# A change to a kernel

A Trainium2 kernel in raw Bass. Each change is traced through the code before it is run; then its result is given, and at the end why.

## The inputs

From the reference program:

~~~python
D_MODEL = 1024
BATCH = 1
SEQ = 512
DEPTH = 1
DEC_BATCH = 8
DEC_SEQ = 8
PAST_LEN = 2048
PAGE_SIZE = 128
SSM_WIDTH = D_MODEL // 2
SSM_GROUP = 16
SSM_GROUPS = SSM_WIDTH // SSM_GROUP
SSM_STATE = 64
DT_MIN = 0.001
DT_MAX = 0.1
SWA_HEADS = 8
SWA_KV_HEADS = 2
SWA_REP = SWA_HEADS // SWA_KV_HEADS
SWA_HEAD_DIM = 64
SWA_WIDTH = SWA_HEADS * SWA_HEAD_DIM
SWA_KV_WIDTH = SWA_KV_HEADS * SWA_HEAD_DIM
WINDOW = 128
REL_BUCKETS = 32
REL_MAX_DIST = 128
MEM_TOKENS = 256
MEM_HEADS = 4
MEM_HEAD_DIM = 128
MEM_WIDTH = MEM_HEADS * MEM_HEAD_DIM
N_BRANCHES = 3
IN_SPLITS = (SSM_WIDTH, SWA_WIDTH, SWA_KV_WIDTH, SWA_KV_WIDTH, MEM_WIDTH)
IN_COLS = sum(IN_SPLITS) + N_BRANCHES * D_MODEL
N_EXPERT_GROUPS = 4
EXPERTS_PER_GROUP = 8
N_EXPERTS = N_EXPERT_GROUPS * EXPERTS_PER_GROUP
TOP_K_IN_GROUP = 2
D_EXPERT = D_MODEL // 4
EPS = 1e-6
NEG_INF = -1e30
kernel_name = 'hybrid_s5_swa_sink_memx_hmoe_step'
~~~

The reference program's inputs, by name, type and shape:

~~~text
x_prompt: float32 [1, 512, 1024]
x_sample: float32 [8, 8, 1024]
cache_swa_k: float32 [1, 8, 128, 2, 64]
cache_swa_v: float32 [1, 8, 128, 2, 64]
state_ssm_re: float32 [1, 8, 32, 64]
state_ssm_im: float32 [1, 8, 32, 64]
cache_mem_k: float32 [1, 8, 256, 4, 128]
cache_mem_v: float32 [1, 8, 256, 4, 128]
mem_prompt: float32 [1, 256, 1024]
norm1_g: float32 [1, 1024]
w_in: float32 [1, 1024, 4864]
lam_re: float32 [1, 32, 64]
lam_im: float32 [1, 32, 64]
log_dt: float32 [1, 32]
bm_re: float32 [1, 32, 64, 16]
bm_im: float32 [1, 32, 64, 16]
cm_re: float32 [1, 32, 16, 64]
cm_im: float32 [1, 32, 16, 64]
d_skip: float32 [1, 512]
w_glu: float32 [1, 512, 512]
b_glu: float32 [1, 512]
sinks: float32 [1, 8]
rel_table: float32 [32, 8]
mem_norm_g: float32 [1, 1024]
w_mem_kv: float32 [1, 1024, 1024]
w_br_ssm: float32 [1, 512, 1024]
w_br_swa: float32 [1, 512, 1024]
w_br_mem: float32 [1, 512, 1024]
w_out: float32 [1, 1024, 1024]
norm2_g: float32 [1, 1024]
w_rg: float32 [1, 1024, 4]
b_rg: float32 [1, 4]
w_rexp: float32 [1, 1024, 32]
b_rexp: float32 [1, 32]
w_e_gate: float32 [1, 32, 1024, 256]
w_e_up: float32 [1, 32, 1024, 256]
w_e_down: float32 [1, 32, 256, 1024]
final_norm_g: float32 [1024]
~~~

## The kernel

This version passes the check below. Parts that the changes do not touch are left out, as marked.

~~~python
from contextlib import ExitStack
import concourse.bass as bass
from concourse import mybir
F32 = mybir.dt.float32
F32R = mybir.dt.float32r
U32 = mybir.dt.uint32
I32 = mybir.dt.int32
ALU = mybir.AluOpType
ACT = mybir.ActivationFunctionType
AX = mybir.AxisListType.X
P = 128
D = 1024
KT = D // P
NP_, NB, NQ = 512, 8, 8
T = NP_ + NB * NQ
TT = 5
ROWS = [128, 128, 128, 128, 64]
WROWS, WTOK = [64, 128, 128, 128, 128], [512, 0, 128, 256, 384]
TH = T // 2
# ... lines 20 to 27 left out
PAIRS = 2 * T
# ... lines 29 to 33 left out
WB = 2048
# ... lines 35 to 39 left out
O_W = 0
O_X = 8192
O_TH = 12800
O_Z = 17408
O_O = 19712
# ... lines 45 to 47 left out
O_UG = 26624
O_KT = 28928
O_KV = 29504
O_RS, O_EPS, O_KTS = 30784, 30800, 30816
O_ID = 31328
O_ONE = 31456
O_SM = 31584
O_PW = 32608
O_A = 34336
O_XH = O_A + 18688
# ... lines 58 to 65 left out
A_VT, A_Y, A_UC, A_TAIL = O_A, O_A + 4096, O_A + 8704, O_A + 12800
# ... lines 67 to 70 left out
A_ZERO = A_TAIL + 5184
# ... lines 72 to 74 left out
A_MK, A_MV = O_A, O_A + 2048
A_MKV, A_KMT, A_SB, A_SKT = O_A + 4096, O_A + 6144, O_A + 7168, O_A + 7444
A_SC, A_PT, A_BI, A_SV, A_SVN = O_A + 8532, O_A + 10580, O_A + 12628, O_A + 14676, O_A + 15700
A_QZ, A_QS, A_SEL = O_A + 16724, O_A + 17748, O_A + 18004
A_THG = O_A + 8704
O_QM = O_O + 2304
A_WG = [O_W + 2048, O_W + 4096, O_A + 4096, O_A + 6144, O_A + 10240]
A_OSH, A_OMH = O_Z, O_A + 10240
def x_high(kt, half):
# ... lines 84 to 91 stand in the diff
         ("p", 2): O_A + 4096, ("g", 6): O_A, ("g", 7): O_A + 2048, ("p", 3): O_A + 6144,
         ("w", 0): O_A, ("w", 1): O_A + 2048, ("w", 2): O_A + 4096, ("w", 3): O_A + 6144}
# ... lines 94 to 104 stand in the diff
    return (26368, 28672)[kt // 4] + kt % 4 * NB * NQ
def of_sums(whats):
    return [part for w in whats for part in ([w + (k,) for k in range(3)] if isinstance(w, tuple) and w[0] == "m" else [w])]
HIGHS, LOWS = of_sums(HIGHS), of_sums(LOWS)
M_X2 = O_X
M_X2T = O_X + 2048
M_G2, M_WR, M_BR, M_GT = O_TH, O_TH + 2048, O_TH + 2368, O_TH + 2408
M_R = O_TH + 2416
M_XG, M_XGT = O_X + 2048, 26624
# ... lines 114 to 158 left out
R_GX, R_GE, R_EP, R_EM, R_ED = _take(TT), _take(4 * TT), _take(32), _take(8 * TT), _take(TT)
R_EK, R_M, R_MC = _take(2 * TT), _take(32 * TT), _take(32 * TT)
R_MK = O_KT + 3 * NP_
R_TM = O_PW + 1024
R_SIDE = R_TM + 192
R_SEL = [O_X + 4096 + 128 * t for t in range(4)] + [R_SIDE]
# ... lines 165 to 169 left out
R_EV, R_TB = _take(256), _take(64)
# ... lines 171 to 173 left out
PICKED = {0: 2, 1: 1, **PE_TILES}
L_HI, L_LO, L_SEL, L_W = M_YO + 1024, M_XGT, M_XG + 1024, R_SS + 13
L_ONE, L_TMP = O_TH + 2048, R_TB + 32
L_OH = [R_SIDE + 128 * t for t in range(4)] + [R_SEL[3]]
# ... lines 178 to 187 stand in the diff
    n = len(UNITS)
    jobs += ["S0"]
    for i in range(n + 1):
        jobs += [f"S{i + 1}"] if i + 1 < n else pieces_at(i)[:1]
        jobs += [f"O{i - 1}"] if i >= 1 else []
        jobs += [f"R{i - 2}"] if i >= 2 and UNITS[i - 2][0] in ("ws", "ms") else []
        jobs += pieces_at(i) if i + 1 < n else pieces_at(i)[1:]
        jobs += [f"T{i}"] if i < n else []
    jobs += pieces_at(n + 1)
# ... lines 197 to 244 left out
def build(nc, small, ssm, h0, xT, x, memT, mem, wstream, wexp, bias, sbias, skT, sv, mkT, mv, cache_k, cache_v,
# ... lines 246 to 250 left out
    y_d = nc.dram_tensor("expert_rows", [PAIRS, D], F32)
    def regions(name, dtype):
        tensors = []
        with ExitStack() as stack:
            for i, (start, end) in enumerate(REGIONS):
                tensors.append(stack.enter_context(nc.sbuf_tensor(f"{name}{i}", [P, end - start], dtype)))
        return tensors
    sb, sr = regions("sb", F32), regions("sr", F32R)
    with ExitStack() as ctx:
        def sem(name):
            return ctx.enter_context(nc.semaphore(name))
# ... lines 262 to 268 left out
        def at(off, *dims, p0=0, pn=P):
            return view(sb, off, dims, p0, pn)
        def r32(off, n):
            return view(sr, off, ((1, n),))
        def pat(i, off, *dims, p0=0, pn=P):
            return bass.AP(ps[i], p0 * 1024 + off, [[1024, pn]] + [[s, n] for s, n in dims])
        ident = at(O_ID, (1, 128))
        ps_ready = sem("ps_ready")
# ... lines 277 to 279 left out
        w_used = sem("w_used")
# ... lines 281 to 285 left out
        x_sq, consts_set, gx_ready, xn_ready = sem("x_sq"), sem("consts_set"), sem("gx_ready"), sem("xn_ready")
        rs_ready, diag_ready = sem("rs_ready"), sem("diag_ready")
        u_sb, kv_sb, kT_sb, kts_sb, q_sb = (sem(n) for n in ("u_sb", "kv_sb", "kT_sb", "kts_sb", "q_sb"))
        u_out, kvs_out = sem("u_out"), sem("kvs_out")
        w0_ready = [sem(f"w0_ready{i}") for i in range(3)]
        ssm_act, ang_ready, par_ready, ssm_built = sem("ssm_act"), sem("ang_ready"), sem("par_ready"), sem("ssm_built")
        ks_sb, vt_sb, ug_sb = sem("ks_sb"), sem("vt_sb"), sem("ug_sb")
        scanned = sem("scanned")
# ... lines 294 to 305 left out
        hi_ready, lo_ready, sel0_ready = sem("hi_ready"), sem("lo_ready"), sem("sel0_ready")
        half_sb = sem("half_sb")
        t_ready, up_sb, root_ready = sem("t_ready"), sem("up_sb"), sem("root_ready")
# ... lines 309 to 318 left out
        cleared, slot_oh, slot_ps, y_half, y_hi, y_lo = (sem(n) for n in (
# ... lines 320 to 322 left out
        def pair(job):
            return J[job] % 4
        def filled(eng, job):
            eng.wait_ge(ps_ready, J[job] + 1)
# ... lines 327 to 336 left out
        class Chain:
# ... lines 338 to 344 left out
            def free(self, ins, job):
                self.do(ins, ps_free[pair(job)], free_count(job))
# ... lines 347 to 349 left out
        def _(sp):
# ... lines 351 to 357 left out
            sp.dma_start(at(O_W + WB, (1, WB)), wstream[1]).then_inc(w_ready[1], 16)
# ... lines 359 to 362 left out
            sp.dma_start(at(O_W + 2 * WB, (1, WB)), wstream[2]).then_inc(w_ready[2], 16)
            sp.dma_start(at(O_TH, (1, 2048)), ssm).then_inc(ld["ssm"], 16)
            sp.dma_start(at(O_W + 3 * WB, (1, WB)), wstream[3]).then_inc(w_ready[3], 16)
            data = RING
            for b in range(RING, NBLOCKS - 2):
                if not is_high_only(b):
                    sp.wait_ge(w_used, b + 1 - RING)
                    sp.dma_start(at(O_W + b % RING * WB, (1, WB)), wstream[data]).then_inc(w_ready[b % RING], 16)
                    data += 1
            for b in (NBLOCKS - 2, NBLOCKS - 1):
                sp.wait_ge(w_ready[b % RING], 16 * (loads_to(b) - 1))
                filled(sp, f"O{len(UNITS) - 1}" if b == NBLOCKS - 2 else last_piece(("g", 7)))
                sp.dma_start(at(raw_at(b), (1, WB)), wstream[data + b - (NBLOCKS - 2)]).then_inc(w_ready[b % RING], 16)
            def chunk(n, e):
                kind, i, h, x = CHUNKS[n]
                o = 4096 if kind == "d" else 2048 * h
                for off, dims, first, many in SLOTS_E[n % NSLOT]:
                    src = wexp[e, :, o + first:o + first + many]
                    if len(dims) == 2:
                        src = src.rearrange("p (a b) -> p a b", b=dims[1][1])
                    sp.dma_start(at(off, *dims), src).then_inc(ew_ready[n % NSLOT // 2], 16)
            def main_chunk(n):
                chunk(n, 2 * CHUNKS[n][1] + CHUNKS[n][3])
            sp.wait_ge(w_used, NBLOCKS - 5)
# ... lines 387 to 392 left out
            sp.wait_ge(w_used, NBLOCKS - 4)
# ... lines 394 to 404 left out
            sp.wait_ge(w_used, NBLOCKS - 2)
            for n in range(11, 15):
                main_chunk(n)
            sp.wait_ge(w_used, NBLOCKS)
# ... lines 409 to 415 left out
            def load_gain():
                sp.dma_start(at(M_GF, (1, D)), bass.AP(rows.tensor, rows.offset + D, [[0, P], [1, D]])).then_inc(ld["gf"], 16)
            def load_results():
                for t in range(TT):
                    R = WROWS[t]
                    for k in range(2):
                        sp.dma_start(at(A_WG[t] + k * D, (1, D), pn=R),
                                     y_d[k * T + WTOK[t]:k * T + WTOK[t] + R, :]).then_inc(ld_row[t], 16)
# ... lines 424 to 449 left out
        def _(pe):
            blocks_taken = [0]
            def take(job):
                if J[job] >= 4:
                    pe.wait_ge(ps_free[pair(job)], J[job] // 4)
            def weights():
                b = blocks_taken[0]
                blocks_taken[0] += 1
                if not is_high_only(b):
                    pe.wait_ge(w_ready[b % RING], 16 * loads_to(b))
                return raw_at(b)
            owed = []
            def signed(ins):
                if owed:
                    ins.then_inc(*owed.pop(0))
# ... lines 465 to 467 left out
            def three(out, w_hi, w_lo, x_hi, x_lo, start, stop, n=TH, steps=None):
                hi, lo = ((n, 1), (n, 1)) if steps is None else ((s, 2) for s in steps)
                x_hi, x_lo = view(sr, x_hi, (hi, (1, n))), view(sr, x_lo, (lo, (1, n)))
                mm(out, r32(w_hi, 128), x_hi, start=start, stop=False)
                mm(out, r32(w_hi, 128), x_lo, start=False, stop=False)
                return mm(out, r32(w_lo, 128), x_hi, start=False, stop=stop)
            def turn_tile(*a):
                return signed(nc.tensor.transpose(*a))
            def columns(job, w, wstep, src, kts):
                take(job)
# ... lines 478 to 485 stand in the diff
            def split_columns(job, w_hi, w):
                take(job)
                for half in range(2):
                    for kt in range(KT):
# ... lines 490 to 501 stand in the diff
                R = ROWS[t]
                for kt in range(kts):
                    last = mm(pat(pair(job), off, (1, n), pn=R), at(src + kt * srcw + t * 128, (1, R)),
                              at(w + kt * wstep, (1, n)), start=(kt == 0), stop=(kt == kts - 1))
                return last
            def sample_x(kt):
                return O_XG + kt * T + 512
            def side_by_side(job, rows_at, ws):
                for kt in range(KT):
                    if job == "w00":
                        pe.wait_ge(gate_used, 9 + kt)
                    for i, (w, n) in enumerate(ws):
                        last = mm(pat(pair(job), 0, (1, n), p0=64 * i, pn=64), at(rows_at(kt), (1, 64)),
                                  at(w + kt * 256, (1, n)), start=(kt == 0), stop=(kt == KT - 1))
                return last
            pe.wait_ge(consts_set, 2)
            for i in range(WARM):
                mm(pat(0, 0, (1, 256)), at(O_ONE, (1, 128)), at(O_ONE, (0, 2), (1, 128)), start=True, stop=True)
            wu = [O_W]
            for kt in range(KT):
# ... lines 522 to 524 left out
                if kt == 6:
                    weights()
                for t in range(4):
                    mm(pat(pair(f"u{t}"), 0, (1, 256)), at(O_XG + kt * T + t * 128, (1, 128)), at(O_W + kt * 256, (1, 256)),
                       start=(kt == 0), stop=(kt == KT - 1))
# ... lines 530 to 538 stand in the diff
                R = ROWS[t]
# ... lines 540 to 545 stand in the diff
                rows_of(f"kv{t}", 0, w, 256, 256, O_XG, t).then_inc(ps_ready, 1)
            take("kv4")
# ... lines 548 to 566 stand in the diff
                for n in range(4):
                    for j in range(4):
                        g = 16 * i + 4 * n + j
# ... lines 570 to 575 stand in the diff
                for n in range(8):
                    last = turn_tile(pat(pair(f"VT{i}"), n * 128, (1, 128)),
                                               at(O_O + (8 * i + n) * 128, (1, 128)), ident)
                last.then_inc(ps_ready, 1)
            for i in range(4):
                pe.wait_ge(up_sb, i + 1)
                take(f"U{i}")
                for n in range(8):
                    g = 8 * i + n
                    last = turn_tile(pat(pair(f"U{i}"), (n // 4) * 512 + (n % 4) * NC, (1, NC)),
                                               at(A_UP + i * 1024 + n * 128, (1, 128), pn=NC), at(O_ID, (1, NC), pn=NC))
                last.then_inc(ps_ready, 1)
            for i in range(4):
                pe.wait_ge(vt_sb, i + 1)
                pe.wait_ge(ug_sb, i + 1)
                take(f"B{i}")
                for n in range(8):
                    g = 8 * i + n
# ... lines 594 to 601 stand in the diff
            pe.wait_ge(ld["T"], 16 * L)
            pe.wait_ge(scanned, 1)
            for i in range(4):
                take(f"Y{i}")
                for n in range(8):
                    g = 8 * i + n
                    dst = pat(pair(f"Y{i}"), n * 128, (1, 128), pn=NC)
                    mm(dst, at(O_UG + g * NC, (1, NC)), at(A_VT + g * 128, (1, 128)), start=True, stop=False)
                    last = mm(dst, at(A_S + g, (G, NC)), at(A_Y + g * 144 + CH, (1, 128)), start=False, stop=True)
                last.then_inc(ps_ready, 1)
            for j in range(0, EARLY, 2):
                split_block([f"g{j}", f"g{j + 1}"])
            for i in range(4):
# ... lines 615 to 619 left out
                last.then_inc(ps_ready, 1)
            for i in range(4):
                w = weights()
                take(f"mm{i}")
                pe.wait_ge(lo_ready, LOWS.index(f"mm{i}") + 1)
# ... lines 625 to 629 left out
                last.then_inc(ps_ready, 1)
# ... lines 631 to 637 left out
            last.then_inc(ps_ready, 1)
            pe.wait_ge(z_sb, 4)
            w = weights()
            for m in range(4):
                columns(f"G{m}", w + m * 128, 512, O_Z, 4).then_inc(ps_ready, 1)
            owed.append((w_used, 1))
            def scores(n):
# ... lines 645 to 675 left out
                last.then_inc(ps_ready, 1)
            def turn(n):
# ... lines 678 to 695 left out
                last.then_inc(ps_ready, 1)
            def outputs(n):
# ... lines 698 to 734 left out
                last.then_inc(ps_ready, 1)
            def rotate(n):
                pe.wait_ge(sel_ready, SAMPLE.index(n) + 1)
# ... lines 738 to 740 left out
                last.then_inc(ps_ready, 1)
# ... lines 742 to 749 left out
            def piece(name):
# ... lines 751 to 756 left out
                if kind != "c":
                    pe.wait_ge(lo_ready, LOWS.index(blk) + 1)
# ... lines 759 to 769 left out
                else:
                    if name == "p0":
                        pe.wait_ge(lo_ready, LOWS.index("os") + 1)
                    if name == "p8":
                        pe.wait_ge(lo_ready, LOWS.index("om") + 1)
# ... lines 775 to 780 left out
                last.then_inc(ps_ready, 1)
# ... lines 782 to 807 left out
            def turn_norm(t):
# ... lines 809 to 814 left out
                last.then_inc(ps_ready, 1)
            def logits(t):
# ... lines 817 to 824 left out
                last.then_inc(ps_ready, 1)
            def ranks(t):
# ... lines 827 to 833 left out
                last.then_inc(ps_ready, 1)
            def table(t):
# ... lines 836 to 844 left out
                last.then_inc(ps_ready, 1)
            w_out = [None] * 4
            for b in (0, 2):
                w_out[b], w_out[b + 1] = weights(), weights()
                take(f"w{b}0")
                side_by_side(f"w{b}0", sample_at, [(w_out[b], 256), (w_out[b + 1], 256)]).then_inc(ps_ready, 1)
            for b in range(4):
                job = f"w{b}1"
                take(job)
                pe.wait_ge(lo_ready, LOWS.index(("w", b)) + 1)
# ... lines 855 to 857 left out
                last.then_inc(ps_ready, 1)
# ... lines 859 to 863 left out
            for t in range(2, TT):
                for b in (0, 2):
# ... lines 866 to 873 left out
                    last.then_inc(ps_ready, 1)
# ... lines 875 to 880 left out
            def first_rows(t):
# ... lines 882 to 891 left out
                if t in (0, 3):
                    last.then_inc(ps_ready, 1)
# ... lines 894 to 904 left out
            mm(pat(pair("cnt"), 0, (1, 32)), at(O_ONE, (1, 128)), at(R_MC + (TT - 1) * 32, (1, 32)),
               start=True, stop=True).then_inc(ps_ready, 1)
# ... lines 907 to 1045 left out
        def _(act):
            c = Chain(act, act_step)
            fn = nc.scalar.activation
            act.dma_start(at(O_SM + S_IN, (1, N_SMALL)), small).then_inc(ld["small"], 16)
# ... lines 1050 to 1053 left out
            act.dma_start(at(O_ID, (1, 128)), const[:, 0:128]).then_inc(ld["const"], 16)
            act.wait_ge(ld["small"], 16)
            fn(at(O_SM + S_T, (1, 32)), at(O_SM + S_LD, (1, 32)), ACT.Exp).then_inc(ssm_act, 1)
            act.wait_ge(ang_ready, 1)
            fn(at(O_SM + S_T + 32, (1, 32)), at(O_SM + S_T + 64, (1, 32)), ACT.Exp).then_inc(ssm_act, 1)
            fn(at(O_SM + S_T + 96, (1, 64)), at(O_SM + S_T + 160, (1, 64)), ACT.Sin).then_inc(ssm_act, 1)
            act.wait_ge(consts_set, 2)
# ... lines 1061 to 1066 left out
            fn(at(O_RS, (1, TT)), at(O_RS, (1, TT)), ACT.Sqrt, scale=1.0 / D, bias=at(O_EPS, (1, 1))).then_inc(root_ready, 1)
# ... lines 1068 to 1072 left out
            def copy_sides(job, dst, n, to):
                filled(act, job)
                for i in range(2):
                    ins = fn(at(dst + i * n, (1, n), pn=64), pat(pair(job), 0, (1, n), p0=64 * i, pn=64), ACT.Copy,
                             scale=at(O_RS + 4, (1, 1), p0=64 * i, pn=64))
# ... lines 1078 to 1082 left out
            def high_x(part):
                dst, src, n = X_PARTS[part]
                fn(r32(dst, n), at(O_X + src, (1, n)), ACT.Copy).then_inc(hi_ready, 1)
            def early_high(b):
                act.wait_ge(w_ready[b % RING], 16 * loads_to(b))
                fn(r32(EARLY_HI[b], WB), at(raw_at(b), (1, WB)), ACT.Copy).then_inc(hi_ready, 1)
            act.wait_ge(rs_ready, 1)
            for t in range(TT - 1):
# ... lines 1091 to 1105 stand in the diff
                    copy_out("kT", at(O_KT, (1, T)), pat(pair("kT"), 0, (1, T)), kT_sb)
                    for side in range(2):
# ... lines 1108 to 1139 stand in the diff
                         pat(p, 0, (128, 8), (CH, L), (1, CH), pn=NC), yc_sb)
            def early_gate(j):
                job = f"g{j}"
                filled(act, job)
                c.free(fn(at(O_UG + j * T, (TH, 2), (1, TH)), pat(pair(job), 0, (512, 2), (1, TH)), ACT.Tanh, scale=0.5), job)
            for i in range(4):
# ... lines 1146 to 1148 left out
                fn(at(A_GL + (i % 2) * 1024, (1, 1024), pn=NC), at(A_GL + (i % 2) * 1024, (1, 1024), pn=NC), ACT.Tanh,
                   scale=0.7978845608028654).then_inc(gelu_th, 1)
            def high_weights(block):
                b = block_index(block)
                act.wait_ge(w_ready[b % RING], 16 * loads_to(b))
                if block == ("g", 2):
                    act.wait_ge(w_used, b + 2 - RING)
                fn(r32(high_at(block), 2048), at(raw_at(b), (1, WB)), ACT.Copy).then_inc(hi_ready, 1)
            def high_memory(i):
                b = MEM_BLOCK + i
                act.wait_ge(w_ready[b % RING], 16 * loads_to(b))
                fn(r32(A_MMH[i], WB), at(raw_at(b), (1, WB)), ACT.Copy).then_inc(hi_ready, 1)
            early_gate(1)
# ... lines 1162 to 1168 stand in the diff
            act.sem_inc(gate_sb, EARLY)
            for i in range(4):
                filled(act, f"Z{i}")
                for half in range(2):
                    ins = fn(at(O_Z + i * T + half * 4, (1, 4), (L, NC)), pat(pair(f"Z{i}"), half * 512, (NC, 4), (1, NC)),
                             ACT.Copy, scale=0.5)
                    if half:
                        c.free(ins, f"Z{i}")
                    else:
# ... lines 1178 to 1183 stand in the diff
                fn(at(A_MKV, (1, D)), at(A_MV + t * D, (1, D)), ACT.Square, accum_out=at(O_RS + 8 + t, (1, 1))).then_inc(memsq, 1)
            filled(act, "mm0")
            high_memory(2)
            act.wait_ge(memsq, 2)
            fn(at(O_RS + 8, (1, 2)), at(O_RS + 8, (1, 2)), ACT.Sqrt, scale=1.0 / D, bias=at(O_EPS, (1, 1))).then_inc(root_ready, 1)
            act.wait_ge(rs_ready, 2)
            for i in range(4):
                filled(act, f"mm{i}")
                c.do(fn(at(A_MKV + i * 256, (1, 256)), pat(pair(f"mm{i}"), 0, (1, 256)), ACT.Copy, scale=at(O_RS + 8, (1, 1))))
                copy_out(f"mm{i}", at(A_MKV + 1024 + i * 256, (1, 256)), pat(pair(f"mm{i}"), 512, (1, 256)), mkv_sb,
                         scale=at(O_RS + 9, (1, 1)))
# ... lines 1195 to 1277 left out
            def high(dst, src, n):
                fn(r32(dst, n), at(src, (1, n)), ACT.Copy).then_inc(hi_ready, 1)
            def high_sum(d):
                act.wait_ge(gate_used, 9 + d)
                for tiles in SUM_PARTS:
                    src = O_TH + d * T + WTOK[tiles[0]]
# ... lines 1284 to 1288 left out
                    ins.then_inc(hi_ready, 1)
# ... lines 1290 to 1356 left out
            for t in range(TT):
# ... lines 1358 to 1371 left out
                fn(ss, ss, ACT.Sqrt, scale=1.0 / D, bias=at(O_EPS, (1, 1), pn=R)).then_inc(rt_ready, 1)
# ... lines 1373 to 1375 left out
            fn(last, last, ACT.Copy, scale=at(R_SS + 4, (1, 1), pn=WROWS[4])).then_inc(x2_ready, 1)
# ... lines 1377 to 1405 left out
            for half in range(2):
                act.wait_ge(*((y_ps, NPAIR) if half else (y_half, 1)))
                fn(r32(L_HI + half * 512, 512), pat(3, half * 512, (1, 512)), ACT.Copy, scale=at(L_W, (1, 1))).then_inc(y_hi, 1)
# ... lines 1409 to 1411 left out
            for t in range(TT):
# ... lines 1413 to 1417 left out
                fn(ss, ss, ACT.Sqrt, scale=1.0 / D, bias=at(O_EPS, (1, 1), pn=R)).then_inc(rootf, 1)
        @block.vector
        def _(dve):
# ... lines 1421 to 1428 left out
            v.memset(at(O_RS, (1, 16)), 1.0).then_inc(consts_set, 1)
            dve.wait_ge(consts_set, 1)
            op(v.memset(at(O_EPS, (1, 1)), EPS))
            v.memset(at(O_ONE, (1, 128)), 1.0).then_inc(consts_set, 1)
            v.memset(at(A_ZERO, (1, 512)), 0.0).then_inc(consts_set, 1)
# ... lines 1434 to 1496 left out
            filled(dve, "rsb")
            for kt in range(KT):
                ins = v.tensor_tensor(at(O_X + kt * T, (1, T)), at(O_XG + kt * T, (1, T)), pat(pair("rsb"), 0, (1, T)), ALU.mult)
                if kt < KT - 1:
                    c.do(ins, xn_ready)
# ... lines 1502 to 1507 stand in the diff
            bst = O_TH + 2048
            def g16(off, n=G):
                return at(off, (CH, n), (1, CH))
            def fb(k):
                return at(O_SM + S_T + 32 * k, (1, G), (0, CH))
            tmp = O_Z
            op(v.tensor_tensor(g16(br_), g16(b1), fb(11), ALU.mult), False)
# ... lines 1515 to 1525 stand in the diff
                op(v.tensor_tensor(dst, at(c1 + g0 * CH, (CH, 16), (0, 9), (1, CH)), at(P1 + g0, (1, 16), (32, 9), (0, CH)),
                                   ALU.mult), False)
                op(v.tensor_tensor(at(tmp, *dims), at(c2 + g0 * CH, (CH, 16), (0, 9), (1, CH)),
                                   at(P2 + g0, (1, 16), (32, 9), (0, CH)), ALU.mult))
                ins = v.tensor_tensor(at(A_Y + g0 * 144, (1, 2304)), at(A_Y + g0 * 144, (1, 2304)), at(tmp, (1, 2304)), ALU.add)
                if hf:
                    c.do(ins, ssm_built)
                else:
                    c.do(ins)
# ... lines 1535 to 1540 stand in the diff
                                   at(Q1 + 7 * 32 + g0, (1, 16), (-32, L), (0, CH)), ALU.mult), False)
                op(v.tensor_tensor(at(tmp, *dims), at(bi_ + g0 * CH, (CH, 16), (0, L), (1, CH)),
                                   at(Q2 + 7 * 32 + g0, (1, 16), (-32, L), (0, CH)), ALU.mult))
                ins = v.tensor_tensor(at(O_O + g0 * 128, (1, 2048)), at(O_O + g0 * 128, (1, 2048)), at(tmp, (1, 2048)), ALU.add)
                if hf:
                    c.do(ins, ssm_built)
                else:
                    c.do(ins)
                c.settle()
            dve.wait_ge(ld["const"], 16)
# ... lines 1551 to 1573 stand in the diff
                op(v.tensor_copy(at(ks, (1, 512)), pat(p, 0, (1, 512))))
                c.free(v.tensor_tensor(at(ks, (128, 4), (1, CH)), pat(p, 0, (128, 4), (1, CH)),
# ... lines 1576 to 1582 stand in the diff
                dve.wait_ge(k_out[n], 32)
            filled(dve, "U3")
            op(v.memset(slot(0), 0.0), False)
            op(v.memset(slot(0, 1), 0.0))
            dve.sem_inc(par_ready, 1)
            for i in range(4):
                filled(dve, f"B{i}")
                p = pair(f"B{i}")
                for n in range(2):
                    g0 = 8 * i + 4 * n
                    op(v.tensor_copy(at(A_S + G + g0, (G, PC - 1), (1, 4)), pat(p, n * 512, (1, PC - 1), (NC, 4))), False)
                    ins = v.tensor_copy(at(A_S + 72 * G + g0, (G, 1 + NB), (1, 4)), pat(p, n * 512 + PC - 1, (1, 1 + NB), (NC, 4)))
                    if n == 0:
                        c.do(ins)
                    else:
                        c.free(ins, f"B{i}")
            c.settle()
# ... lines 1600 to 1606 stand in the diff
            for base, src in ((er, pr), (ei, pi)):
                op(v.tensor_copy(at(base, (1, G)), pw(src, 8)), False)
            c.settle()
# ... lines 1610 to 1638 left out
                op(v.tensor_tensor(at(ta, (1, 224 * n)), at(ta, (1, 224 * n)), at(tb, (1, 224 * n)), ALU.add))
                here = at(A_S + 8 * k * G, (8 * G, n), (G, 7), (1, G))
                op(v.tensor_tensor(here, here, at(ta, *many), ALU.add))
# ... lines 1642 to 1652 stand in the diff
            dve.wait_ge(ld["h0"], 16)
            op(v.tensor_scalar(slot(64, 1, NB, 0, 64), slot(64, 1, NB, 0, 64), -1.0, None, ALU.mult))
            own = (G, NB), (1, G)
            for comp, (factor, t) in enumerate(((c8, ta), (c8 + 96, tb))):
                op(v.tensor_tensor(at(t, *own), at(factor, (0, NB), (1, G)), at(A_S + comp * CS + 64 * G, *own), ALU.mult), comp == 1)
# ... lines 1658 to 1664 stand in the diff
                dve.wait_ge(yc_sb, i + 1)
                op(v.scalar_tensor_tensor(gl, yc, 0.044715, yc, ALU.mult, ALU.mult))
                c.do(v.scalar_tensor_tensor(gl, gl, 1.0, yc, ALU.add, ALU.mult), gelu_in)
            def gelu_end(i):
# ... lines 1669 to 1682 left out
            def low_memory(what, src, hi):
                dve.wait_ge(hi_ready, HIGHS.index(what) + 1)
                v.tensor_tensor(r32(src, 2048), at(src, (1, 2048)), r32(hi, 2048).bitcast(F32), ALU.subtract).then_inc(lo_ready, 1)
# ... lines 1686 to 1694 left out
            dve.wait_ge(cleared, 16)
# ... lines 1696 to 1707 left out
            ins = v.scalar_tensor_tensor(at(O_Z, (1, 4 * T)), at(A_THG, (1, 4 * T)), 1.0, at(O_Z, (1, 4 * T)), ALU.add, ALU.mult)
# ... lines 1709 to 1712 left out
            def maxima(n):
# ... lines 1714 to 1718 left out
                if kind in ("w", "ws"):
# ... lines 1720 to 1727 left out
                    else:
# ... lines 1729 to 1731 left out
                        for kv in range(2):
                            ins = v.scalar_tensor_tensor(at(sc + kv * 512, (256, 2), (1, keys)),
# ... lines 1734 to 1748 left out
            def divide(n):
                kind, a, b = UNITS[n]
                if kind in ("w", "ws"):
                    dve.wait_ge(exp_ready, SWA.index(n) + 1)
# ... lines 1753 to 1802 left out
            def low(what, src, hi, n):
                k = HIGHS.index(what) + 1
                dve.wait_ge(hi_ready, k)
                v.tensor_tensor(r32(src, n), at(src, (1, n)), r32(hi, n).bitcast(F32), ALU.subtract).then_inc(lo_ready, 1)
            def low_weights(block):
                low(block, raw_at(block_index(block)), high_at(block), WB)
            def low_sum(d):
                for k, tiles in enumerate(SUM_PARTS):
                    src = O_TH + d * T + WTOK[tiles[0]]
                    dve.wait_ge(hi_ready, HIGHS.index(("m", d, k)) + 1)
                    if len(tiles) == 1:
                        lo, x, hi = r32(sum_at(tiles[0], d, 0), 128), at(src, (1, 128)), r32(sum_at(tiles[0], d, 1), 128)
                    else:
                        (lo, hi), x = ([sum_at(t, d, h) for t in tiles] for h in (0, 1)), at(src, (128, 2), (1, 128))
                        lo, hi = (view(sr, a, ((b - a, 2), (1, 128))) for a, b in (lo, hi))
                    v.tensor_tensor(lo, x, hi.bitcast(F32), ALU.subtract).then_inc(lo_ready, 1)
# ... lines 1819 to 1893 left out
            def choose(t):
                R, lg, gm, ix = WROWS[t], R_LG + 40 * t, R_GM + 8 * t, R_IX + 8 * t
                em, gx, mk = R_EM + 8 * t, R_GX + t, R_MK + 32 * t
# ... lines 1897 to 1918 left out
                if t:
                    ins = v.tensor_tensor(mc, at(R_MC + 32 * (t - 1), (1, 32)), at(R_M + 32 * t, (1, 32)), ALU.add)
# ... lines 1921 to 1923 left out
            def place_rows(t):
                R, mk = WROWS[t], R_MK + 32 * t
# ... lines 1926 to 1932 left out
            def select_first(t):
                R, mk, sel, tmp = WROWS[t], R_MK + 32 * t, R_SEL[t], R_SIDE + 128
# ... lines 1935 to 1953 left out
            def add_table(t):
                filled(dve, f"tb{t}")
                tb, part = at(R_TB, (1, 32)), pat(pair(f"tb{t}"), 0, (1, 32))
# ... lines 1957 to 2082 left out
            for half in range(2):
                dve.wait_ge(y_hi, half + 1)
                v.scalar_tensor_tensor(r32(L_LO + half * 512, 512), pat(3, half * 512, (1, 512)), at(L_W, (1, 1)),
                                       r32(L_HI + half * 512, 512).bitcast(F32), ALU.mult, ALU.subtract).then_inc(y_lo, 1)
            main, c = c, Chain(dve, over_step)
            with dve.If(overflow(dve) > 0):
# ... lines 2089 to 2109 left out
                for dst, n in ((L_HI, 1024), (L_LO, 1024), (L_SEL, 640)):
                    v.memset(r32(dst, n).bitcast(F32), 0.0).then_inc(y_lo, 1)
# ... lines 2112 to 2149 left out
        def _(pool):
            stores = [0]
            def store(dst, src):
                pool.dma_start(dst, src).then_inc(out_st, 16)
                stores[0] += 1
            pool.wait_ge(consts_set, 3)
            pool.dma_start(k_d[:, :, 0:112].rearrange("(a g) h c -> (g h) a c", g=8),
                           at(A_ZERO, (0, 4), (1, 112))).then_inc(u_out, 16)
# ... lines 2158 to 2163 left out
            pool.wait_ge(kv_sb, TT)
            pool.dma_start(kvs_d[:, :], at(O_KV + 4 * 256, (1, 256), pn=64)).then_inc(kvs_out, 16)
# ... lines 2166 to 2179 left out
            pool.wait_ge(scanned, 1)
            store(out_ssm, at(A_S + 72 * G, (1, 9 * G)))
            filled(pool, "Y3")
            pool.dma_start(at(A_MK, (1, KT * MEM)), memT).then_inc(ld["memT"], 16)
            pool.dma_start(at(A_MV, (D, 2), (1, D)), mem.rearrange("(t p) d -> p t d", p=P)).then_inc(ld["mem"], 16)
# ... lines 2185 to 2202 left out
            for a in range(2):
                for part, src in enumerate((mkT, mv)):
                    if part or a:
                        filled(pool, f"{'S' if part else 'O'}{UNITS.index(('ms', a if part else a - 1, 0))}")
                    for b4 in range(4):
                        pool.dma_start(at(A_MK + b4 * 1024, (1, 1024)), src[4 * a + b4]).then_inc(ld_kv[b4], 16)
            for t in range(TT):
                R = WROWS[t]
                if t == TT - 2:
                    pool.wait_ge(lo_ready, LOWS.index(("m", 4, 2)) + 1)
                    pool.dma_start(at(M_WR, (1, 368)), wr).then_inc(ld["wr"], 16)
                    pool.dma_start(at(M_G2, (1, D)), bass.AP(rows.tensor, rows.offset, [[0, P], [1, D]])).then_inc(ld["rows"], 16)
                    pool.dma_start(at(R_TRI, (1, N_CONST - 128)), const[:, 128:N_CONST]).then_inc(ld["rows"], 16)
                filled(pool, "p7" if t < TT - 2 else "p15")
                if t == TT - 1:
                    pool.wait_ge(lo_ready, LOWS.index(("m", 7, 2)) + 1)
# ... lines 2219 to 2239 left out
            def scatter(i):
                pool.wait_ge(y_copied, i + 1)
                if i == 0:
                    pool.wait_ge(cleared, 16)
                pool.indirect_dma_start(
                    out=y_d[:, :], out_offset=bass.IndirectOffsetOnAxis(at(M_IDX + i, (1, 1)).bitcast(U32), 0),
                    in_=at(M_YO + (i % 2) * 1024, (1, D)), in_offset=None,
                    bounds_check=PAIRS - 1, oob_is_err=False).then_inc(y_sent[i % 2], 16)
# ... lines 2248 to 2297 left out
    at = np.cumsum([0, 512, 512, 256, 512])
# ... lines 2299 to 2365 left out
~~~

## The check

Each version is built for the chip and then run in the instruction-level simulator with its race detector on. The run must end, and the outputs must be finite and agree with the reference within bounds. A version can fail by a data race, a semaphore race, a deadlock, NaN or inf, wrong values, a read of memory that it has not written, or a refusal by the build. The simulator fills memory that was never written with NaN and refuses most reads of bytes that still belong to an earlier tile.

## Change 1, to the kernel above

~~~diff
--- before.py
+++ after.py
@@ -84,8 +84,10 @@
     if kt < 6 or (kt == 6 and half == 0):
         return O_XH + kt * T + half * TH
     return O_SM + (kt * 2 + half - 13) * TH
-X_PARTS = [(O_XH, 0, 6 * T + TH), (O_SM, 6 * T + TH, TH), (O_SM + TH, 7 * T, T)]
-EARLY_HI = {5: O_Z + 256, 6: O_A + 8704, 7: O_A + 10752, 8: O_Z + 256, 9: O_A + 8704, 10: O_A + 10752, 11: O_O, 12: O_Z + 256}
+X_PARTS = [(O_XH + kt * T, kt * T, T) for kt in range(6)]
+X_PARTS += [(O_XH + 6 * T, 6 * T, TH), (O_SM, 6 * T + TH, TH), (O_SM + TH, 7 * T, T)]
+XS = [f"x{part}" for part in range(len(X_PARTS))]
+EARLY_HI = {3: O_UG, 4: O_A, 5: O_A + 2048, 6: O_UG, 7: O_A + 10752, 8: O_Z + 256, 9: O_A + 8704, 10: O_A + 10752, 11: O_Z + 256, 12: O_O}
 def raw_at(b):
     return {NBLOCKS - 2: O_A + 8192, NBLOCKS - 1: O_A + 12544}.get(b, O_W + (b % RING) * WB)
 HI_AT = {("p", 0): O_A, ("p", 1): O_A + 2048, ("g", 3): A_BI, ("g", 4): O_A, ("g", 5): O_UG,
@@ -94,11 +96,11 @@
 SUM_AT = {1: (24320, 24832, 25344, 25856), 2: tuple(O_A + at for at in (16640, 17152, 17664, 18176)),
           3: (28928, 29440, 27648, 28160), 4: (29952, 30816, 26624, 27136)}
 SUM_PARTS = ((1,), (2,), (3, 4))
-A_MKH, A_MMH = O_A + 14848, [A_TAIL, O_O, A_TAIL, O_A + 8704]
+A_MKH, A_MMH = O_A + 14848, [A_TAIL, O_A + 10752, A_TAIL, O_A + 8704]
 MEM_BLOCK = 13
-HIGHS = ["x0", "x1", "x2", 5, 6, 7, 8, 9, 10, 11, 12, "mk", "mm0", "mm1", "mm2", "mm3", ("g", 2), ("g", 3), "os", ("p", 0), ("p", 1), ("g", 4), ("g", 5), "om", ("p", 2), ("g", 6), ("m", 0), ("g", 7),
+HIGHS = XS + [3, 4, 5, 6, 7, 8, 9, 10, 11, 12, "mk", "mm0", "mm1", "mm2", "mm3", ("g", 2), ("g", 3), "os", ("p", 0), ("p", 1), ("g", 4), ("g", 5), "om", ("p", 2), ("g", 6), ("m", 0), ("g", 7),
          ("m", 1), ("p", 3), ("m", 2), ("m", 3), ("w", 0), ("m", 4), ("w", 1), ("m", 5), ("m", 6), ("m", 7), ("w", 2), ("w", 3)]
-LOWS = [5, "x1", "x2", "x0"] + [what for what in HIGHS[4:] if not (isinstance(what, tuple) and what[0] == "w")] + [("w", b) for b in range(4)]
+LOWS = [what for what in HIGHS if not (isinstance(what, tuple) and what[0] == "w")] + [("w", b) for b in range(4)]
 def sum_at(t, kt, high):
     return SUM_AT[t][2 * (kt // 4) + high] + kt % 4 * 128
 def sample_at(kt):
@@ -178,10 +180,10 @@
 assert 10 * OVER <= 40 * TT
 assert _at[0] <= O_H and R_MK + 64 * TT <= O_RS
 def plan_jobs():
-    jobs = [f"u{t}" for t in range(TT)] + ["rsb"] + [f"kv{t}" for t in range(TT)]
-    jobs += ["q0", "kT"] + [f"q{m}" for m in range(1, 4)] + [f"K{i}" for i in range(2)]
+    jobs = [f"u{t}" for t in range(TT - 1)] + ["rsb", "u4"] + [f"kv{t}" for t in range(TT)]
+    jobs += ["q0", "kT"] + [f"q{m}" for m in range(1, 4)] + ["g00", "g01"] + [f"K{i}" for i in range(2)] + ["g02", "g03"]
     jobs += [f"VT{i}" for i in range(4)] + [f"U{i}" for i in range(4)] + [f"B{i}" for i in range(4)]
-    jobs += [f"g0{d}" for d in range(8)] + [f"qm{m}" for m in range(4)] + [f"Y{i}" for i in range(4)]
+    jobs += [f"g0{d}" for d in range(4, 8)] + [f"qm{m}" for m in range(4)] + [f"Y{i}" for i in range(4)]
     jobs += [f"g{j}" for j in range(EARLY)]
     jobs += [f"Z{i}" for i in range(4)] + [f"mm{i}" for i in range(4)] + ["kmT"]
     jobs += [f"G{m}" for m in range(4)]
@@ -478,8 +480,6 @@
                 p = pair(job)
                 for half in range(2):
                     for kt in range(kts):
-                        if job == "q0" and half == 0:
-                            pe.wait_ge(xn_ready, kt + 1)
                         last = mm(pat(p, half * 512, (1, TH)), at(w + kt * wstep, (1, 128)),
                                   at(src + kt * T + half * TH, (1, TH)), start=(kt == 0), stop=(kt == kts - 1))
                 return last
@@ -490,12 +490,14 @@
                         last = three(pat(pair(job), half * 512, (1, TH)), w_hi + kt * 256, w + kt * 256, x_high(kt, half),
                                      O_X + kt * T + half * TH, kt == 0, kt == KT - 1)
                 return last
-            def split_block(jobs):
+            def split_block(jobs, between=None):
                 b = blocks_taken[0]
                 w = weights()
                 pe.wait_ge(lo_ready, LOWS.index(b) + 1)
                 for i, job in enumerate(jobs):
                     split_columns(job, EARLY_HI[b] + i * 128, w + i * 128).then_inc(ps_ready, 1)
+                    if i == 0 and between:
+                        between()
                 owed.append((w_used, 1))
             def rows_of(job, off, w, wn, n, src, t, kts=KT, wstep=None, srcw=T):
                 wstep = wn if wstep is None else wstep
@@ -530,9 +532,6 @@
             wu.append(weights())
             for t in range(4):
                 rows_of(f"u{t}", 256, wu[1], 256, 256, O_XG, t).then_inc(ps_ready, 1)
-            take("u4")
-            side_by_side("u4", sample_x, [(wu[0], 256), (wu[1], 256)]).then_inc(ps_ready, 1)
-            owed.append((w_used, 2))
             pe.wait_ge(diag_ready, 1)
             take("rsb")
             for t in range(TT):
@@ -540,6 +539,9 @@
                 last = mm(pat(pair("rsb"), t * 128, (1, R)), at(O_ONE, (1, 128), pn=R), at(O_DG + t * 128, (1, R), pn=R),
                           start=True, stop=True)
             last.then_inc(ps_ready, 1)
+            take("u4")
+            side_by_side("u4", sample_x, [(wu[0], 256), (wu[1], 256)]).then_inc(ps_ready, 1)
+            owed.append((w_used, 2))
             w = weights()
             for t in range(TT - 1):
                 take(f"kv{t}")
@@ -548,19 +550,17 @@
             side_by_side("kv4", sample_x, [(w, 128), (w + 128, 128)]).then_inc(ps_ready, 1)
             owed.append((w_used, 1))
             pe.wait_ge(ld["const"], 16)
-            for m in range(4):
-                if m % 2 == 0:
-                    w = weights()
-                columns(f"q{m}", w + (m % 2) * 128, 256, O_X, KT).then_inc(ps_ready, 1)
-                if m == 0:
-                    pe.wait_ge(kv_sb, TT)
-                    take("kT")
-                    for t in range(TT):
-                        last = turn_tile(pat(pair("kT"), t * 128, (1, ROWS[t])),
-                                         at(O_KV + t * 256, (1, 128), pn=ROWS[t]), at(O_ID, (1, ROWS[t]), pn=ROWS[t]))
-                    last.then_inc(ps_ready, 1)
-                if m % 2:
-                    owed.append((w_used, 1))
+            def turn_keys():
+                pe.wait_ge(kv_sb, TT)
+                take("kT")
+                for t in range(TT):
+                    last = turn_tile(pat(pair("kT"), t * 128, (1, ROWS[t])),
+                                     at(O_KV + t * 256, (1, 128), pn=ROWS[t]), at(O_ID, (1, ROWS[t]), pn=ROWS[t]))
+                last.then_inc(ps_ready, 1)
+            pe.wait_ge(lo_ready, LOWS.index(XS[-1]) + 1)
+            split_block(["q0", "q1"], turn_keys)
+            split_block(["q2", "q3"])
+            split_block(["g00", "g01"])
             pe.wait_ge(ssm_built, 1)
             for i in range(2):
                 take(f"K{i}")
@@ -570,6 +570,7 @@
                         last = mm(pat(pair(f"K{i}"), n * 128, (1, 128), p0=32 * j, pn=CH), at(O_TH + 2048 + g * CH, (1, CH)),
                                   at(A_Y + g * 144, (1, 128)), start=True, stop=True)
                 last.then_inc(ps_ready, 1)
+            split_block(["g02", "g03"])
             pe.wait_ge(ssm_built, 2)
             for i in range(4):
                 take(f"VT{i}")
@@ -594,8 +595,7 @@
                     last = mm(pat(pair(f"B{i}"), (n // 4) * 512 + (n % 4) * NC, (1, NC)), at(A_VT + g * 128, (1, 128)),
                               at(O_UG + g * NC, (1, NC)), start=True, stop=True)
                 last.then_inc(ps_ready, 1)
-            pe.wait_ge(lo_ready, LOWS.index("x0") + 1)
-            for d in range(0, 8, 2):
+            for d in range(4, 8, 2):
                 split_block([f"g0{d}", f"g0{d + 1}"])
             for m in range(0, 4, 2):
                 split_block([f"qm{m}", f"qm{m + 1}"])
@@ -1091,15 +1091,27 @@
                 R = ROWS[t]
                 copy_out(f"u{t}", at(A_US + t * 512, (1, 512), pn=R), pat(pair(f"u{t}"), 0, (1, 512), pn=R), u_sb,
                          scale=at(O_RS + t, (1, 1), pn=R))
+            def gate_zero(d):
+                filled(act, f"g0{d}")
+                c.free(fn(at(O_TH + d * T, (TH, 2), (1, TH)), pat(pair(f"g0{d}"), 0, (512, 2), (1, TH)), ACT.Tanh, scale=0.5),
+                       f"g0{d}")
             copy_sides("u4", A_US + 4 * 512, 256, u_sb)
+            for part in range(7):
+                act.wait_ge(xn_ready, part + 1)
+                high_x(part)
             for t in range(TT - 1):
                 R = ROWS[t]
                 copy_out(f"kv{t}", at(O_KV + t * 256, (1, 256), pn=R), pat(pair(f"kv{t}"), 0, (1, 256), pn=R), kv_sb,
                          scale=at(O_RS + t, (1, 1), pn=R))
+                if t == 0:
+                    act.wait_ge(lo_ready, 1)
+                    act.wait_ge(xn_ready, KT)
+                    high_x(7)
+                    high_x(8)
+                    early_high(3)
+                if t == 1:
+                    early_high(4)
             copy_sides("kv4", O_KV + 4 * 256, 128, kv_sb)
-            act.wait_ge(consts_set, 3)
-            act.dma_start(y_d[:, :].rearrange("(p a) (h c) -> p (a h) c", p=P, c=512),
-                          at(A_ZERO, (0, 2 * PAIRS // P), (1, 512))).then_inc(cleared, 16)
             for m in range(4):
                 copy_out(f"q{m}", at(O_Q + m * T, (TH, 2), (1, TH)), pat(pair(f"q{m}"), 0, (512, 2), (1, TH)), q_sb)
                 if m == 0:
@@ -1108,32 +1120,31 @@
                         fn(at(O_KTS, (1, NP_), p0=64 * side, pn=64), at(O_KT, (1, NP_), p0=64 - 64 * side, pn=64), ACT.Copy)\
                             .then_inc(kts_sb, 1)
                 if m == 1:
-                    act.wait_ge(xn_ready, KT)
-                    high_x(0)
-                if m == 2:
-                    act.wait_ge(ssm_built, 2)
-                    high_x(1)
-                    high_x(2)
                     early_high(5)
+            early_high(6)
+            gate_zero(0)
+            gate_zero(1)
+            act.wait_ge(up_sb, 4)
+            early_high(7)
+            filled(act, "K1")
+            gate_zero(2)
+            gate_zero(3)
             for i in range(4):
                 copy_out(f"VT{i}", at(A_VT + i * 1024, (1, 1024)), pat(pair(f"VT{i}"), 0, (1, 1024)), vt_sb)
             for i in range(4):
                 copy_out(f"U{i}", at(O_UG + i * 8 * NC, (4 * NC, 2), (1, 4 * NC)),
                          pat(pair(f"U{i}"), 0, (512, 2), (1, 4 * NC)), ug_sb)
-            act.wait_ge(up_sb, 4)
-            early_high(6)
-            early_high(7)
-            for d in range(8):
-                filled(act, f"g0{d}")
-                c.free(fn(at(O_TH + d * T, (TH, 2), (1, TH)), pat(pair(f"g0{d}"), 0, (512, 2), (1, TH)), ACT.Tanh, scale=0.5),
-                       f"g0{d}")
-                if d == 7:
-                    act.wait_ge(scanned, 1)
-                if d % 2:
-                    early_high(8 + d // 2)
-            early_high(12)
+            early_high(8)
+            early_high(9)
+            for d in range(4, 8):
+                gate_zero(d)
+                if d == 5:
+                    early_high(10)
+            early_high(11)
             for m in range(4):
                 copy_out(f"qm{m}", at(O_QM + m * T, (TH, 2), (1, TH)), pat(pair(f"qm{m}"), 0, (512, 2), (1, TH)), qm_sb)
+            act.wait_ge(scanned, 1)
+            early_high(12)
             for i in range(4):
                 p = pair(f"Y{i}")
                 copy_out(f"Y{i}", at(A_UC + i * 1024, (CH, 8), (128, L), (1, CH), pn=NC),
@@ -1162,7 +1173,6 @@
             act.wait_ge(memn, 1)
             fn(r32(A_MKH, 2048), at(A_MK, (1, 2048)), ACT.Copy).then_inc(hi_ready, 1)
             high_memory(0)
-            high_memory(1)
             for j in range(2, EARLY):
                 early_gate(j)
             act.wait_ge(*c.last)
@@ -1178,6 +1188,9 @@
                         c.do(ins)
                 act.wait_ge(*c.last)
                 act.sem_inc(z_sb, 1)
+                if i == 0:
+                    filled(act, "Z3")
+                    high_memory(1)
             act.wait_ge(ld["mem"], 16)
             for t in range(2):
                 wait_pos(act, memsq, t)
@@ -1502,6 +1515,14 @@
             c.free(ins, "rsb")
             c.settle()
             dve.sem_inc(xn_ready, 1)
+            def low_x(part):
+                hi, src, n = X_PARTS[part]
+                dve.wait_ge(hi_ready, HIGHS.index(f"x{part}") + 1)
+                v.tensor_tensor(r32(O_X + src, n), at(O_X + src, (1, n)), r32(hi, n).bitcast(F32), ALU.subtract).then_inc(lo_ready, 1)
+            def early_low(b):
+                dve.wait_ge(hi_ready, HIGHS.index(b) + 1)
+                v.tensor_tensor(r32(raw_at(b), WB), at(raw_at(b), (1, WB)), r32(EARLY_HI[b], WB).bitcast(F32),
+                                ALU.subtract).then_inc(lo_ready, 1)
             dve.wait_ge(ld["ssm"], 16)
             b1, b2, c1, c2 = (O_TH + 512 * k for k in range(4))
             br_, bi_ = O_TH + 2560, O_TH + 3072
@@ -1515,11 +1536,16 @@
             op(v.tensor_tensor(g16(tmp), g16(b2), fb(12), ALU.mult), False)
             op(v.tensor_tensor(g16(bi_), g16(b2), fb(11), ALU.mult), False)
             op(v.tensor_tensor(g16(tmp + 512), g16(b1), fb(12), ALU.mult))
+            for part in range(len(X_PARTS)):
+                low_x(part)
             op(v.tensor_tensor(at(br_, (1, 512)), at(br_, (1, 512)), at(tmp, (1, 512)), ALU.subtract), False)
             op(v.tensor_tensor(at(bi_, (1, 512)), at(bi_, (1, 512)), at(tmp + 512, (1, 512)), ALU.add))
             op(v.tensor_copy(at(bst, (1, 512), pn=64), at(br_, (1, 512), pn=64)), False)
             op(v.tensor_copy(at(bst, (1, 512), p0=64, pn=64), at(bi_, (1, 512), p0=64, pn=64)))
+            early_low(3)
             for hf in range(2):
+                if hf:
+                    early_low(4)
                 dims = ((144, 16), (CH, 9), (1, CH))
                 g0 = 16 * hf
                 dst = at(A_Y + g0 * 144, *dims)
@@ -1535,6 +1561,8 @@
                 c.settle()
             filled(dve, "kv4")
             for hf in range(2):
+                if hf:
+                    early_low(5)
                 dims = ((128, 16), (CH, L), (1, CH))
                 g0 = 16 * hf
                 op(v.tensor_tensor(at(O_O + g0 * 128, *dims), at(br_ + g0 * CH, (CH, 16), (0, L), (1, CH)),
@@ -1551,23 +1579,13 @@
             for j in range(4):
                 op(v.tensor_tensor(at(tmp, (CH, 8), (1, CH), p0=32 * j, pn=CH), at(O_ID + 32 * j, (0, 8), (1, CH), p0=32 * j, pn=CH),
                                    at(O_SM + S_DS + j, (4, 8), (0, CH), p0=32 * j, pn=CH), ALU.mult), j == 3)
-            def low_x(part):
-                hi, src, n = X_PARTS[part]
-                dve.wait_ge(hi_ready, HIGHS.index(f"x{part}") + 1)
-                v.tensor_tensor(r32(O_X + src, n), at(O_X + src, (1, n)), r32(hi, n).bitcast(F32), ALU.subtract).then_inc(lo_ready, 1)
-            def early_low(b):
-                dve.wait_ge(hi_ready, HIGHS.index(b) + 1)
-                v.tensor_tensor(r32(raw_at(b), WB), at(raw_at(b), (1, WB)), r32(EARLY_HI[b], WB).bitcast(F32),
-                                ALU.subtract).then_inc(lo_ready, 1)
             dve.wait_ge(u_out, 16 * (TT + 1))
             dve.wait_ge(ld["uc"], 16)
             for i in range(4):
                 c.do(v.tensor_copy(at(A_UP + i * 1024, (128, 8), (CH, L), (1, CH), pn=NC),
                                    at(A_UC + i * 128, (CH, 8), (512, L), (1, CH), pn=NC)), up_sb)
-            early_low(5)
-            filled(dve, "q3")
-            low_x(1)
-            low_x(2)
+            early_low(6)
+            early_low(7)
             for i in range(2):
                 filled(dve, f"K{i}")
                 p, ks = pair(f"K{i}"), A_KS + i * 512
@@ -1576,7 +1594,6 @@
                                        at(tmp + i * 64, (CH, 4), (1, CH)), ALU.add), f"K{i}")
                 c.settle()
                 dve.sem_inc(ks_sb, 1)
-            low_x(0)
             def slot(n, comp=0, cnt=1, p0=0, pn=P):
                 return at(A_S + comp * SLOTS * G + n * G, (1, cnt * G), p0=p0, pn=pn)
             for n in range(4):
@@ -1600,7 +1617,7 @@
             for a, cnt in ((1, PC - 1), (72, 1 + NB)):
                 op(v.tensor_scalar(slot(a, 1, cnt, 0, 64), slot(a, 0, cnt, 64, 64), -1.0, None, ALU.mult), False)
                 op(v.tensor_copy(slot(a, 1, cnt, 64, 64), slot(a, 0, cnt, 0, 64)), False)
-            early_low(6)
+            early_low(8)
             er, ei, et, c8 = O_PW + 576, O_PW + 832, O_PW + 1088, O_PW + 1600
             c64, ta, tb = O_O + 2176, O_O, O_O + 1024
             CS = SLOTS * G
@@ -1642,11 +1659,10 @@
             for j in range(1, 8):
                 inside(j)
                 if j == 4:
-                    early_low(7)
-            early_low(8)
+                    early_low(9)
+            early_low(10)
             for k in range(1, 8):
                 advance((8 * k - 1) * G, (8 * k + 7) * G, c64)
-            early_low(9)
             carry(1, 4)
             carry(5, 3)
             advance((PC - 1) * G, 72 * G, c8)
@@ -1658,7 +1674,7 @@
             for t in (ta, tb):
                 op(v.tensor_tensor(at(A_S + 73 * G, *own), at(A_S + 73 * G, *own), at(t, *own), ALU.add))
             dve.sem_inc(scanned, 1)
-            for b in (10, 11, 12):
+            for b in (11, 12):
                 early_low(b)
             def gelu_begin(i):
                 yc, gl = at(A_UC + i * 1024, (1, 1024), pn=NC), at(A_GL + (i % 2) * 1024, (1, 1024), pn=NC)
~~~

### Trace

1. The hunks, in order.
- Tables: `X_PARTS` grows from 3 to 9 parts. `EARLY_HI` gains 3 and 4 and moves 5, 6, 8, 11 and 12. `A_MMH[1]` goes from `O_O` to `O_A + 10752`. `HIGHS` and `LOWS` are re-ordered.
- `plan_jobs`: `rsb` goes before `u4`; `g00` to `g03` move around `K0`/`K1`. This shifts PSUM pairs and `ps_ready` counts.
- PE: the `xn_ready` wait is dropped and `split_block` gets `between`. `u4` follows `rsb`. q0 to q3 become split products and `turn_keys` runs between q0 and q1. g0 blocks 5 and 6 move earlier.
- ACT: `gate_zero` is new. High copies move into the kv and q loops. `act.wait_ge(consts_set, 3)` and the DMA of `A_ZERO` into `y_d` with `.then_inc(cleared, 16)` are removed. `high_memory(1)` moves behind `Z3`.
- DVE: `low_x` and `early_low` are defined earlier, and their calls are spread through the ssm build and scan.

2. Do the counts on `hi_ready` follow `HIGHS`? ACT issues parts 0 to 6, then 7, 8, blocks 3 (kv0), 4 (kv1), 5 (q1), 6, 7, 8, 9, 10 (after d=5), 11 and 12, then mk, mm0, mm1, mm2. The list reads x0 to x8, 3 to 12, mk, mm0 and so on. They match, and block 3 waits for count 10.

3. Do the counts on `lo_ready` follow `LOWS`? DVE issues nine `low_x`, then 3, 4, 5, 6, 7, 8, 9, 10, 11, 12. The new list has exactly that order. PE waits 9 for `XS[-1]`, then 10 for block 3 and 11 for block 4. This closes.

4. Do the job order and the issue order agree? Jobs are u0 to u3 = 0 to 3, rsb = 4, u4 = 5, kv0 to kv4 = 6 to 10, q0 = 11, kT = 12, q1 = 13, q2 = 14, q3 = 15, g00 = 16, g01 = 17, K0 = 18, K1 = 19, g02 = 20, g03 = 21, VT0 = 22. PE issues rsb, u4, kv, q0, `between()` for kT, q1, then the rest in that order. ACT drains q0, kT, q1, q2, q3, then `gate_zero(0)` and `(1)`. DVE drains K0 and K1. The orders agree.

5. Can the head of the pipeline lock? ACT at kv0 waits `lo_ready` 1. DVE gives it from `low_x(0)`, which needs only the high copy of part 0, already issued before the kv loop. Part 6 waits `xn_ready` 7 and reads `6 * T` to `6 * T + TH`, product kt=6, so that count suffices. DVE then waits for x7, which ACT writes after kv0, and kv0 needs neither x7 nor x8. PE's q0 waits for DVE. There is no cycle.

6. Are the weight blocks loaded in time? With four 2048-column slots below `O_X = 8192`, block 4 needs `w_used` 1, signalled by the first kv matmul through `owed`. Block 5 needs 2, also given there. Block 6 needs 3, signed by q0's first matmul, which waits for low 3. Block 7 needs 4, signed by q2. `early_high(6)` comes after q3 and `early_high(7)` after that. Both close.

7. Are the high buffers free? Block 6 reuses `O_UG` after block 3: `early_high(6)` follows the copy of q3, and q3 filled implies q1 is complete, since the Trainium skill's TensorE page has matmuls completing in program order. Block 10 reuses block 7's `O_A + 10752` after `gate_zero(5)`. Block 11 reuses block 8's `O_Z + 256` after `gate_zero(7)`. Blocks 4 and 5 sit in `A_VT`; VT0 is copied only after it is filled, behind g01. Block 12 in `O_O` waits for `scanned`. Other occupants of `O_A` and `O_UG` at the early time, such as `A_US`, have their addresses in lines left out.

8. Does `gate_zero` overwrite live ssm data in `O_TH`? Gates 0 and 1 write 0 to 1151, touching b1, b2 and the start of c1 at 1024. `gate_zero(0)` needs g00, which needs low 5, issued by DVE in the second trip of the V loop, after the `A_Y` loops that read c1 and c2. Gate 3 writes 1728 to 2303 and touches `bst` at 2048, which PE reads for K; `filled(act, "K1")` stands before it. Gate 4 reaches `br_` at 2560, and g04 comes after VT, whose tiles need `ssm_built` 2. These close.

9. Is `O_SM` overwritten too soon by parts 7 and 8, which cover `O_SM` to `O_SM + 863`? The two `fb(11)`/`fb(12)` pairs of products are issued before `low_x(0)`, and the `lo_ready` wait stands before `high_x(7)`. Part 0's increment comes after those four products on DVE's in-order datapath. Where P1, Q1 and `S_DS` lie is in lines left out, so nothing more is claimed.

10. Does the late end of the ordering lock? `early_low(10)` precedes the advances. `early_high(10)` needs g05, hence low 7, issued before K. `early_high(11)` needs g07, hence low 8, issued before the scan proper. `early_high(12)` needs `scanned`, which DVE signals before low 11 and 12. PE's first qm block needs low 9, its second low 10. ACT copies all qm before waiting for `scanned`; none of that depends on low 11 or 12. No cycle.

11. `high_memory(1)` now writes `O_A + 10752` after `Z3` is filled. Block 10, the previous high tenant, was consumed by qm3, long before. `A_UC`, columns up to `O_A + 12800`, feeds gelu, whose results lead to Z. PE needs low mm1 only for `mm1`, after Z. This closes on the printed lines.

12. Which waits went with the removed DMA? The removed lines are `act.wait_ge(consts_set, 3)` and `act.dma_start(y_d[:, :].rearrange(...), at(A_ZERO, ...)).then_inc(cleared, 16)`. Still standing are `dve.wait_ge(cleared, 16)`, before the Z product, and `pool.wait_ge(cleared, 16)` in `scatter(0)`. Does any added line increment `cleared`? None does: the ACT hunk goes from 15 lines to 27, all accounted for by `gate_zero`, the high-copy loop and the kv additions, and no other hunk names `cleared` or `y_d`. Could an unseen line supply it? A second +16 in the passing code, not ordered behind the first, could have let the wait for 16 be met without the clear of `y_d`, and the threshold 16 is exactly one DMA's full increment. The printed lines therefore show one producer, now gone.

13. What follows? DVE reaches `dve.wait_ge(cleared, 16)` with the semaphore at 0 and stops. The `ins` that completes `O_Z`, before `z_sb` work and G, is never issued behind it, nor are `maxima` and `divide`. ACT and PE then stop at waits on DVE, and Pool at a wait on PE. Pool's own wait in `scatter` would never be met either.

14. Forecast: the split-product rearrangement traces clean where it is visible. The dropped clear leaves two waits without an increment, on every schedule. A race through an unseen address such as `A_US` could be reported earlier, but nothing printed shows one. The expected end is a deadlock at DVE's wait on `cleared`.

Verdict before the run: it deadlocks (chance of passing: 4 in 100).

### Result

The version deadlocked.

~~~text
DeadlockException: Deadlock detected!
simulate(): machine quiescent with 18 timeline(s) still parked — deadlock:
  The program has branches, so an instruction said to be still to come may never run.
  Core 0: DVE is stuck at I-7941 (Memset, kernel.py:1712): cleared (Sem247) is 0 and must be >= 16. Nothing found on this core adds to it.
  Core 0: SP is stuck at I-102 (DMACopy, kernel.py:372): w_used (Sem111) is 18 and must be >= 19. PE I-3218 (Matmult, kernel.py:477) would add 2, but comes 75 instructions after I-3135, where
~~~

## Why change 1 failed

Another version passed the same check. Against the failing version:

~~~diff
--- before.py
+++ after.py
@@ -1112,6 +1112,9 @@
                 if t == 1:
                     early_high(4)
             copy_sides("kv4", O_KV + 4 * 256, 128, kv_sb)
+            act.wait_ge(consts_set, 3)
+            act.dma_start(y_d[:, :].rearrange("(p a) (h c) -> p (a h) c", p=P, c=512),
+                          at(A_ZERO, (0, 2 * PAIRS // P), (1, 512))).then_inc(cleared, 16)
             for m in range(4):
                 copy_out(f"q{m}", at(O_Q + m * T, (TH, 2), (1, TH)), pat(pair(f"q{m}"), 0, (512, 2), (1, TH)), q_sb)
                 if m == 0:
~~~

The change deletes from ACT the lines `act.wait_ge(consts_set, 3)` and `act.dma_start(y_d[:, :].rearrange(...), at(A_ZERO, ...)).then_inc(cleared, 16)`. That DMA zeroed `y_d` and was the only producer of `cleared`. The message confirms it: "Nothing found on this core adds to it".

The consumers stay: `dve.wait_ge(cleared, 16)` and, in `scatter(0)`, `pool.wait_ge(cleared, 16)`. DVE arrives with the semaphore at 0 and parks at I-7941, a Memset. This holds on every schedule. SP, which waits for `w_used` to reach 19 while it is 18, is blocked by PE work that comes after I-3135. That this goes back to DVE is likely, since the message is cut off there.

The repair restores the wait and the DMA after `copy_sides("kv4", ...)`, where they stood in the first kernel. One DMA gives the full 16. It is a cure: it brings back both the increment and the zeroing that the waits guard, whereas deleting the waits would have left `y_d` uncleared.

The rule that a wait needs an increment to reach its value comes from the code and the message. The Trainium skill's page on debugging hangs lists unsatisfiable semaphore waits as a cause of hangs, so a chip would hang too (not run).

The trace in hindsight. Step 12 decided it, by setting the removed increment against the two waits that remained. The message confirms its inference of a single producer.

Step 1 is false in one detail: `EARLY_HI` moves 5, 6, 11 and 12, while 8 stays at `O_Z + 256`; nothing in the forecast rests on it.

Step 13 is right about the stop but false in "The `ins` that completes `O_Z`, before `z_sb` work and G". ACT itself raises `z_sb` after each Z copy with `act.sem_inc(z_sb, 1)`, and PE issues G after `pe.wait_ge(z_sb, 4)`. Neither waits for that DVE product, which reads `A_THG` and so likely follows G.

Steps 7 and 9 left addresses open (`A_US`, P1, Q1, `S_DS`) because their lines are left out. The repair changes none of that code and passes, which settles those doubts for the simulator's check only.

To carry over. When a change moves work around inside a block and drops a DMA, search for every wait on the semaphore that the DMA incremented, and confirm that another printed increment can reach the waited value.
